# A change to a kernel

A Trainium2 kernel in raw Bass. Each change is traced through the code before it is run; then its result is given, and at the end why.

## The inputs

From the reference program:

~~~python
D_MODEL = 1024
BATCH = 1
SEQ = 256
DEPTH = 2
HEAD_DIM = 64
MLA_HEADS = D_MODEL // 2 // HEAD_DIM
MLA_NOPE = 64
MLA_ROPE = 32
MLA_QK = MLA_NOPE + MLA_ROPE
MLA_V = HEAD_DIM
Q_LORA = 3 * D_MODEL // 8
KV_LORA = D_MODEL // 4
ROPE_THETA = 10000.0
Q_BLOCK = 128
DIL_HEADS = D_MODEL // 2 // HEAD_DIM
DIL_HD = HEAD_DIM
DIL_PATTERNS = ((128, 1), (512, 4), (2048, 16))
DIL_Q_BLOCK = 64
N_BUCKETS = 32
MAX_DIST = 1024
MIX_WIDTH = MLA_HEADS * MLA_V + DIL_HEADS * DIL_HD
IN_SPLITS = (Q_LORA, KV_LORA, MLA_ROPE, DIL_HEADS * DIL_HD, DIL_HEADS * DIL_HD, DIL_HEADS * DIL_HD)
IN_WIDTH = sum(IN_SPLITS)
D_FF = 2816
CONV_W = 3
EPS = 1e-6
GRID_W = 64
CTX_LEN = 256
ATTN_W = D_MODEL // 2
N_Q_HEADS = ATTN_W // HEAD_DIM
N_KV_HEADS = max(1, N_Q_HEADS // 4)
GQA_GROUP = N_Q_HEADS // N_KV_HEADS
KV_W = N_KV_HEADS * HEAD_DIM
ROPE_AXIS_DIM = HEAD_DIM // 2
FOURIER_W = D_MODEL // 4
FOURIER_GROUPS = 4
FOURIER_GROUP_DIM = FOURIER_W // FOURIER_GROUPS
HYENA_BANDS = 16
def setup_inputs(seed=0):
    out = dict(first_inputs(seed))
    for name, value in second_inputs(seed + 1).items():
        if name != "x":
            out[name + "_2"] = value
    return out
def setup_inputs(seed=0):
    import zlib
    import numpy as np
    out = dict(_drawn_inputs(seed))
    spreads = {}
    factors = {'attn_norm': 7.655,
     'g_cq': 8.0,
     'g_ckv': 8.0,
     'g_mla_q': 8.0,
     'g_mla_k': 8.0,
     'g_dil_q': 8.0,
     'g_dil_k': 8.0,
     'conv_b': 5.238,
     'g_pre_mix_2': 3.54,
     'g_post_mix_2': 16.594,
     'g_post_ffn_2': 20.339,
     'g_q_2': 8.0,
     'g_k_2': 8.0,
     'b_hy_conv_2': 30.431,
     'hy_b1_2': 6.263,
     'hy_fr1_2': 8.0,
     'hy_b2_2': 4.174,
     'hy_fr2_2': 8.0,
     'b_ffn_conv_2': 7.129,
     'g_pre_ffn_2': 3.62}
    for name, (base, spread) in spreads.items():
        noise = np.random.default_rng([zlib.crc32(name.encode()), seed]).standard_normal(out[name].shape)
        drawn = base * np.exp(spread * noise) if base else spread * noise
        out[name] = jnp.asarray(drawn.astype(out[name].dtype))
    for name, factor in factors.items():
        out[name] = (out[name] * factor).astype(out[name].dtype)
    return out
~~~

## The kernel

This version passes the check below. Parts that the changes do not touch are left out, as marked.

~~~python
from contextlib import ExitStack
import numpy as np
import concourse.bass as bass
from concourse import mybir
F32 = mybir.dt.float32
I32 = mybir.dt.int32
FR = mybir.dt.float32r
ALU = mybir.AluOpType
ACT = mybir.ActivationFunctionType
AX_X = mybir.AxisListType.X
P = 128
SEQ, D, L = 256, 1024, 2
KD = D // P
NT = SEQ // P
HEADS, HD, MQK, ROPE = 8, 64, 96, 32
QL, KVL = 384, 256
DFF = 2816
NJ = DFF // P
# ... lines 19 to 39 left out
COL = {}
_at = 0
for _n, _r in COLS:
    COL[_n] = _at
    _at += _r
NCOLS = _at
NGRP = (NCOLS + P - 1) // P
# ... lines 47 to 92 left out
def build(nc, A, out, known):
# ... lines 94 to 98 left out
    with ctx:
# ... lines 100 to 102 left out
        hH, hL = hHL[:, 0, :, :], hHL[:, 1, :, :]
        wH = sb("wH", [P, PIECES, PC], FR)
        wL = sb("wL", [P, PIECES, PC], FR)
        colp = sb("colp", [P, NGRP * P])
# ... lines 107 to 126 left out
        modc = sb("modc", [P, L, 2, 48])
        mrow = sb("mrow", [P, 512])
        rowc = sb("rowc", [P, 96])
        grow = sb("grow", [96, P])
# ... lines 131 to 161 left out
        act1 = w_at(11648, NJ, SEQ)
# ... lines 163 to 177 left out
        bqT = w_at(T0 + 7168, 5, 512)
# ... lines 179 to 184 left out
        act2 = w_at(T0, NJ, 512)
# ... lines 186 to 192 left out
        first_high = sem("first_high")
        first_split = sem("first_split")
        block_done = sem("block_done")
# ... lines 196 to 202 left out
        V_full = sem("V_full")
        V_free = sem("V_free")
        S_full = sem("S_full")
        S_free = sem("S_free")
# ... lines 207 to 212 left out
        ffn_act = sem("ffn_act")
# ... lines 214 to 218 left out
        gate_cols = sem("gate_cols")
        gate_stored = sem("gate_stored")
# ... lines 221 to 271 left out
        FULL = {"V": V_full, "S": S_full}
        FREE = {"V": V_free, "S": S_free}
# ... lines 274 to 277 left out
        def mark(cat, *key, by=1):
            count[cat] = count.get(cat, 0) + by
            marks[(cat,) + key] = count[cat]
            if cat in ("V_free", "S_free"):
                marks[(cat,) + key] = marks[("n", cat[0]) + key] + 1
            return by
        def at(cat, *key):
            return known.get((cat,) + key, 1)
        def bank(kind, *key):
            n = known.get(("n", kind) + key, 0)
            return (PSV if kind == "V" else PSS)[:, n % 4, :]
        gate_dram = nc.dram_tensor("gate_scratch", [L, 3, 16, P], F32, kind="Internal").ap()
# ... lines 290 to 294 left out
        def probs(i):
            return S2[:, (i % 4) * 512:(i % 4) * 512 + 512]
        def pT(i):
            return S2[:, 2048 + (i % 4) * 512:2560 + (i % 4) * 512]
# ... lines 299 to 308 left out
        first_piece = {}
# ... lines 310 to 332 left out
        def add_out2(l, c0):
            first_piece[("b2", l), "out", c0 // 512] = len(pieces)
            w = A["w_out_2"][l]
            heads = w[0:512, c0:c0 + 512].rearrange("(g j d) n -> g d j n", g=2, d=HD)
# ... lines 337 to 344 left out
        def add_ffn(wu, wd, ph):
# ... lines 346 to 349 left out
            for j in range(0, NJ, 2):
                r = wd[j * P:(j + 2) * P, :].rearrange("(k p) n -> p k n", p=P)
# ... lines 352 to 363 stand in the diff
        HY = (2, 3, 4, 5, 0, 1)
        OUT_BLOCKS = ((4, 5), (6, 7), (0, 1), (2, 3))
        def add_mod(l, cs):
            for c in cs:
                for h in range(2):
                    add_raw(A["w_mod_2"][l, h * D // 2:(h + 1) * D // 2, :], 512 * c, 512)
# ... lines 370 to 386 left out
        for l in range(L):
            ph = ("b2", l)
            add_mod(1, MOD2[l]["start"])
            first_piece[ph, "hy"] = len(pieces)
            for m in HY[0::2]:
# ... lines 392 to 399 stand in the diff
            add_mod(1, MOD2[l]["ffn"])
            add_ffn(A["w_up_2"][l], A["w_down_2"][l], ph)
            add_mod(1, MOD2[l]["end"])
# ... lines 403 to 444 left out
        def units_block1():
            u = []
            for h in range(8):
                r = slice(64 * (h % 2), 64 * (h % 2) + 64)
                u.append(dict(scores=[(dT[r, h // 2, t * P:(t + 1) * P], dT[r, 4 + h // 2, :], slice(t * SEQ, (t + 1) * SEQ))
                                      for t in range(NT)],
                              bias=[toep[:, h, P:P + SEQ], toep[:, h, 0:SEQ]], nseg=2, half=True,
                              pv=[(dvh[:, k, h, :], t, k, k) for t in range(NT) for k in range(NT)],
                              dst=(4 + h // 2, slice(SEQ, 512))))
            for h in range(8):
                u.append(dict(scores=[(qkT[0:MQK, h, t * P:(t + 1) * P], qkT[0:MQK, 8 + h, :], slice(t * SEQ, (t + 1) * SEQ))
                                      for t in range(NT)], bias=None, nseg=2, half=False,
                              pv=[(vh[:, k, h, :], t, k, k) for t in range(NT) for k in range(NT)],
# ... lines 458 to 479 left out
        units2 = [units_block2(l) for l in range(L)]
# ... lines 481 to 488 left out
        def _(pe):
# ... lines 490 to 493 left out
            def open_(kind, *key):
                n = nth[kind]
                nth[kind] += 1
                marks[("n", kind) + key] = n
                if n >= 4:
                    pe.wait_ge(FREE[kind], n - 3)
                return (PSV if kind == "V" else PSS)[:, n % 4, :]
            def mm(o, a, b, start=True, stop=True):
                return pe.matmul(o, a, b, start=start, stop=stop, skip_group_check=True)
            def chunk():
                while freed[chunk_n[0]][0] != "pe":
                    chunk_n[0] += 1
                i = chunk_n[0]
                chunk_n[0] += 1
                pe.wait_ge(loaded[i % SLOTS], 32 * (i // SLOTS + 1))
                return slot_view(i)
# ... lines 510 to 535 left out
            def transposes(kind, key, pairs, rows=P):
                b = open_(kind, *key)
                for k, (src, cols) in enumerate(pairs):
                    ins = pe.transpose(b[0:src.shape[-1], cols], src, ident[0:rows, 0:rows])
                    if k < len(pairs) - 1:
                        settle(ins)
                ins.then_inc(FULL[kind], mark(kind + "_full", *key))
# ... lines 543 to 584 left out
            def piece_order(banks, n, tail, late=False):
                m = n - PIECES if tail else n
                for q in range(m):
                    w = piece()
                    for b in banks:
                        yield b, q, w
                    owed.append(piece_used)
                ws = []
                turns = [(i, q) for i in range(len(banks)) for q in range(m, n)]
                if late:
                    turns = [(i, q) for i in (0, 1) for q in range(m, n - 1)] + [(0, n - 1), (1, n - 1)] + turns[2 * (n - m):]
                for i, q in turns:
                    if len(ws) <= q - m:
                        ws.append(piece())
                    yield banks[i], q, ws[q - m]
                    if i == len(banks) - 1:
                        owed.append(piece_used)
            def out_steps(ph, tiles, off):
                banks = [(t, "S", open_("S", ph, "out", 0, t), 512) for t in tiles]
                for q, blocks in enumerate(OUT_BLOCKS):
                    w = piece()
                    for t, kind, b, n in banks:
# ... lines 607 to 610 left out
                        if q == KD // 2 - 1:
                            ins.then_inc(S_full, mark("S_full", ph, "out", 0, t))
# ... lines 613 to 621 stand in the diff
                        c = slice(off + t * P, off + (t + 1) * P)
                        kb = blocks[q][k] if blocks else 2 * q + k
                        ins = mm3(b[:, 0:n], (hH[:, kb, c], hL[:, kb, c]), (w[0][:, k, 0:n], w[1][:, k, 0:n]),
                                  q == 0 and k == 0, q == KD // 2 - 1 and k == 1)
                    if q == KD // 2 - 1:
                        ins.then_inc(FULL[kind], mark(kind + "_full", *key, t))
# ... lines 628 to 630 left out
            def tile_split(ntok, *key, head=None):
# ... lines 632 to 638 left out
                ins.then_inc(V_full, mark("V_full", *key))
                owed.append(piece_used)
            def attention(ph, units, l, mods, heads, outward):
                n = len(units) // 2
                turned = "V" if ph == ("b2", 1) else "S"
                for p in range(n + 2):
                    heads(p)
                    if p < n:
                        two = (2 * p, 2 * p + 1)
# ... lines 648 to 651 left out
                        for m, k in order:
                            q, ky, c = units[two[m]]["scores"][k]
                            ins = mm(b[m][:, c], q, ky)
                            if k == segs - 1:
                                ins.then_inc(FULL[kind], mark(kind + "_full", ph, "score", two[m]))
                    if p >= 2:
                        two = (2 * p - 4, 2 * p - 3)
                        pe.wait_ge(FREE[turned], at(turned + "_free", ph, "pT", two[1]))
                        b = open_("V", ph, "pv", two[1])
                        nk = NT if units[two[0]]["nseg"] == 2 else 4
                        for j in range(len(units[two[0]]["pv"])):
                            for m in (0, 1):
                                v, t, k, _ = units[two[m]]["pv"][j]
                                c = (2 * t + k) * P if nk == NT else k * P
                                ins = mm(b[64 * m:64 * m + 64, t * P:(t + 1) * P], v, pT(two[m])[:, c:c + P], start=(k == 0), stop=(k == nk - 1))
                        ins.then_inc(V_full, mark("V_full", ph, "pv", two[1]))
                    if 1 <= p <= n:
                        for i in (2 * p - 2, 2 * p - 1):
                            pe.wait_ge(probs_ready, at("probs_ready", ph, i))
                            transposes(turned, (ph, "pT", i), [(probs(i)[:, c * P:(c + 1) * P], slice(c * P, c * P + P)) for c in range(4)])
                    if p - 1 in mods:
                        modulation_col(l, mods[p - 1])
                    if p in mods:
                        modulation_row(l, mods[p])
                    if p >= n:
                        outward(p - n)
            def modulation(l, cs):
                for i in range(len(cs) + 1 if cs else 0):
                    modulation_step(l, cs, i)
# ... lines 681 to 688 left out
            def modulation_row(l, c, kind="V"):
                b = open_(kind, "modrow", l, c)
                for h in range(2):
                    w = chunk()
                    for k in range(4):
                        o = 22 + 32 * (4 * h + k) - 2 * c
                        ins = mm(b[32 * k:32 * k + 32, :], csil[:, o:o + 32], w[:, k, :], h == 0, h == 1)
                        if (h, k) != (1, 3):
                            settle(ins)
                    owed.append(used)
                ins.then_inc(FULL[kind], mark(kind + "_full", "modrow", l, c))
# ... lines 700 to 756 left out
                            tile_joint(ph, "up", j, g, head=ph + ("ffn",) if (j, g) == (0, 0) else None)
                        else:
                            tile_split(ntok, ph, "up", j, g, head=(ph + ("ffn",), 3) if (j, g) == (0, 0) else None)
# ... lines 760 to 852 left out
            for l in range(L):
                ph = ("b2", l)
                last = l == L - 1
                nt = 2 if last else 4
                ntok = nt * P
# ... lines 858 to 878 left out
                for m in HY:
                    tile_split(ntok, ph, "hy", m, head=(ph + ("mix",), 3 if l else 1) if m == HY[0] else None)
                    if m == 0:
# ... lines 882 to 888 stand in the diff
                if not last:
                    hyena_forward(1)
# ... lines 891 to 897 stand in the diff
                    b = open_("S", ph, "fl", s)
# ... lines 899 to 901 left out
                pe.wait_ge(query_heads, at("query_heads", ph))
# ... lines 903 to 908 stand in the diff
                    for f in range(2):
                        accum(b[:, f * SEQ:f * SEQ + P + 1], [(foud[:, 0, :], fg[s][:, f, 0:P + 1])])
                        accum(b[:, f * SEQ + P + 1:(f + 1) * SEQ], [(foud[:, 1, :], fg[s][:, f, P + 1:SEQ])],
# ... lines 912 to 917 stand in the diff
                    for m in range(2):
# ... lines 919 to 925 stand in the diff
                        pe.wait_ge(S_free, at("S_free", ph, "bkT"))
# ... lines 927 to 933 left out
# ... lines 934 to 939 stand in the diff
                    keep_clock("V", 9)
                to_features2(ph + ("ffn",), range(nt), MOD2[l]["ffn"], (2, 1) if last else (0, 6, 0, 2))
# ... lines 942 to 980 left out
        def ffn_products(gp, ph, ntok, act, midway=None):
# ... lines 982 to 991 left out
                gp.tensor_tensor(act[:, j, 0:ntok], cbuf(2 * j)[:, 0:ntok], cbuf(2 * j + 1)[:, 0:ntok], ALU.mult).then_inc(ffn_act, mark("ffn_act", ph, j))
# ... lines 993 to 1015 left out
        def _(gp):
            def load(o, i, cat, *key):
                gp.dma_start(o, i).then_inc(SEM[cat], mark(cat, *key, by=16))
# ... lines 1019 to 1043 left out
            for l in range(L):
# ... lines 1045 to 1076 left out
                if l < L - 1:
                    gp.wait_ge(rows_normalised, at("rows_normalised", ("b1", l, "ffn"), 1))
                    load(gain_row, A["attn_norm"][l + 1:l + 2, :].to_broadcast([P, D]), "gain_row_in", "mix", l + 1)
                ffn_products(gp, ("b1", l), SEQ, act1, (7, lambda: load_mix_rows(0)) if l == L - 1 else None)
            for l in range(L):
# ... lines 1082 to 1093 stand in the diff
                load(gg[:, 0:sides, :], rows_of(gate_dram[l, 1], sides), "gate_in", ph, "ffn")
# ... lines 1095 to 1101 left out
        def _(v):
# ... lines 1103 to 1108 left out
            def told(cat, *key):
                by = mark(cat, *key)
                newest[0], newest[1] = SEM[cat], marks[(cat,) + key]
                return by
# ... lines 1113 to 1136 left out
            def splits_to(q, ahead=PIECES - 1):
                q = same_section(q, min(q + ahead, len(pieces) - 1))
                while split_n[0] <= q:
                    p = split_n[0]
                    split_n[0] += 1
                    raw, hi, lo = piece_views(p)
                    v.wait_ge(piece_high, p + 1)
                    v.tensor_tensor(lo, raw, hi.bitcast(F32), ALU.subtract).then_inc(piece_split, told("piece_split", p))
            def split_out(dst, src, cat, *key):
                k, c = dst
                v.tensor_copy(hH[:, k, c], src).then_inc(vector_step, step())
                v.wait_ge(vector_step, steps[0])
                return v.tensor_tensor(hL[:, k, c], src, hH[:, k, c].bitcast(F32), ALU.subtract).then_inc(SEM[cat], told(cat, *key))
            def mix_columns(l):
                gcol = colp[:, COL["g_pre_mix_2"] + 8 * l:COL["g_pre_mix_2"] + 8 * l + 8].unsqueeze(1).to_broadcast([P, 2, 8])
                block_columns(modc[:, l, :, 8:16], gcol, modc[:, l, :, 0:8], l, "mix")
            def block_columns(scale, gcol, shift, l, stage_):
                a = rowc[:, 0:64].rearrange("p (d v s k) -> p d v s k", d=2, v=2, s=2)
# ... lines 1155 to 1167 stand in the diff
                v.tensor_copy(grow[0:n, :], b[0:n, 0:P])
                v.tensor_copy(shift_rows[0:64, :], b[0:64, 0:P]).then_inc(vector_step, step())
                v.wait_ge(vector_step, steps[0])
                v.tensor_tensor(shift_rows[32:64, :], b[32:64, 0:P], shift_rows[32:64, :].bitcast(F32), ALU.subtract).then_inc(V_free, told("V_free", *key))
            def gate_half(ph, what, stage_, t, h):
                kind, key, n = "SV"[h] if what == "out" else "VS"[t % 2], (ph, what, h, t) if what == "out" else (ph, what, t, h), slice(h * 512, (h + 1) * 512)
                v.wait_ge(gate_in, at("gate_in", ph, stage_))
                v.wait_ge(sum_of_squares, at("sum_of_squares", ph, "post", stage_, t, *(() if h else ("half",))))
                v.tensor_tensor(mixo[:, t, n], bank(kind, *key), gg[:, t // 2, n], ALU.mult).then_inc(FREE[kind], told(kind + "_free", *key))
# ... lines 1177 to 1305 left out
            def modulation(l, cs):
                for i in range(len(cs) + 1):
                    modulation_step(l, cs, i)
# ... lines 1309 to 1315 left out
            def modulation_row(l, c):
                v.wait_ge(V_full, at("V_full", "modrow", l, c))
                b = bank("V", "modrow", l, c)
                if (l, c) in FIRST:
                    v.tensor_copy(mrow[:, :], b).then_inc(V_free, told("V_free", "modrow", l, c))
                    return
                kind = "S" if (l, BEHIND[l, c]) in S_ROWS else "V"
                v.wait_ge(FREE[kind], at(kind + "_free", "modrow", l, BEHIND[l, c]))
                v.tensor_tensor(mrow[:, :], mrow[:, :], b, ALU.add).then_inc(V_free, told("V_free", "modrow", l, c))
# ... lines 1325 to 1337 stand in the diff
                    bn, fn = (("hy_b1_2", "hy_fr1_2"), ("hy_b2_2", "hy_fr2_2"))[part]
                    h = f"h{part + 1}"
                    v.wait_ge(V_full, at("V_full", ph, h))
                    v.tensor_scalar(ha[0:64, :], bank("V", ph, h)[0:64, 0:SEQ], col(bn, l, 64), col(fn, l, 64),
                                    ALU.add, ALU.mult).then_inc(V_free, told("V_free", ph, h))
# ... lines 1343 to 1348 left out
                        v.tensor_tensor(hfil[:, t, :], bank("V", ph, "h3", t), decay[:, t, :], ALU.mult).then_inc(V_free, told("V_free", ph, "h3", t))
# ... lines 1350 to 1365 left out
                        v.tensor_copy(KFL[l][:, f_, :, :], bank("V", ph, "KF", f_).rearrange("p (r c) -> p r c", r=2)).then_inc(V_free, told("V_free", ph, "KF", f_))
            def first_low(ph, ntok, act):
                v.wait_ge(first_high, at("first_high", ph, 0))
                v.tensor_tensor(hL[:, 0, 0:ntok], act[:, 0, 0:ntok], hH[:, 0, 0:ntok].bitcast(F32), ALU.subtract).then_inc(first_split, told("first_split", ph, 0))
            def ffn_taps(ph, ntok, wname, l):
                for j in range(NJ):
# ... lines 1372 to 1375 left out
                        mix_columns(l + 1)
# ... lines 1377 to 1385 stand in the diff
                        u = j + g * NJ
                        taps(b[g], cbuf(2 * j + g)[:, 0:ntok], ntok, col(wname, l * 132 + u), None, True).then_inc(vector_step, step())
                        k.append(steps[0])
                    for g in range(2):
                        u = j + g * NJ
                        v.wait_ge(vector_step, k[g])
                        taps(b[g], cbuf(2 * j + g)[:, 0:ntok], ntok, None, col(wname, l * 132 + 88 + u), False).then_inc(V_free, told("V_free", ph, "up", j, g))
            def ffn_taps_joint(ph, wname, l, cs=()):
# ... lines 1394 to 1400 left out
                for n in range(2 * NJ):
# ... lines 1402 to 1411 stand in the diff
# ... lines 1412 to 1428 left out
                    v.tensor_copy(colp[:, g * P:g * P + n], bank("V", "cols", g)[:, 0:n]).then_inc(V_free, told("V_free", "cols", g))
            def table_and_angles():
                v.wait_ge(V_full, at("V_full", "table"))
                v.tensor_copy(tabrow, bank("V", "table")[0:HEADS, :]).then_inc(V_free, told("V_free", "table"))
# ... lines 1433 to 1463 left out
                    v.tensor_copy(o, b[:, :].rearrange("p (h d) -> p h d", h=8)).then_inc(V_free, told("V_free", ph, "in", i, 0))
# ... lines 1465 to 1467 left out
                v.tensor_copy(lat[:, 0, 0:QL], b[:, 0:QL]).then_inc(V_free, told("V_free", ph, "in", 0, 0))
# ... lines 1469 to 1479 left out
                v.tensor_copy(qk[:, 0, 8:16, 64:96], b[:, KVL:KVL + ROPE].unsqueeze(1).to_broadcast([P, 8, ROPE])).then_inc(V_free, told("V_free", ph, "in", 1, 0))
# ... lines 1481 to 1525 left out
                        v.tensor_copy(toep[:, h, :], bank("V", "band", h)[:, 0:TOEP]).then_inc(V_free, told("V_free", "band", h))
# ... lines 1527 to 1537 left out
                v.tensor_copy(dvh[:, 0, :, :], bank("V", ph, "in", 4, 0)[:, :].rearrange("p (h d) -> p h d", h=8)).then_inc(V_free, told("V_free", ph, "in", 4, 0))
# ... lines 1539 to 1573 left out
            for l in range(L):
# ... lines 1575 to 1577 left out
                ntok = nt * P
# ... lines 1579 to 1628 left out
                    v.tensor_tensor(h2_[:, :, SEQ - 1:P - 1:-1], even, odd, ALU.subtract).then_inc(V_free, told("V_free", ph, "y", s))
                    v.wait_ge(V_free, at("V_free", ph, "y", s))
                    v.tensor_tensor(h2_, h2_, hy[:, 0:2, c], ALU.mult).then_inc(hyena_value, told("hyena_value", ph, s))
                def hyena_low(s):
# ... lines 1633 to 1635 left out
                    v.tensor_tensor(hL[:, 6:8, c], htmp.rearrange("p (a n) -> p a n", a=2), hH[:, 6:8, c].bitcast(F32), ALU.subtract).then_inc(hyena_out, told("hyena_out", ph, s))
                for i, m in enumerate(HY):
# ... lines 1638 to 1641 left out
                    c = hy[:, m, 0:ntok]
                    taps(b, c, ntok, col("w_hy_conv_2", 18 * l + m), None, True).then_inc(vector_step, step())
# ... lines 1644 to 1650 stand in the diff
                            c = slice(s * SEQ, (s + 1) * SEQ)
# ... lines 1652 to 1661 left out
                            v.tensor_copy(uT[s].rearrange("p t c -> p (t c)"), bank("V", ph, "uT", s)).then_inc(V_free, told("V_free", ph, "uT", s))
# ... lines 1663 to 1715 left out
                for t in range(nt):
                    v.wait_ge(V_full, at("V_full", ph, "bqT", t))
# ... lines 1718 to 1724 stand in the diff
                            v.wait_ge(S_free, at("S_free", ph, "fo", s))
# ... lines 1726 to 1728 left out
                    if p == 3:
                        for s in range(nt // 2):
                            c = slice(s * SEQ, (s + 1) * SEQ)
# ... lines 1732 to 1739 stand in the diff
                transition(ph, "out", "mix", ph + ("ffn",), first_piece[ph, "up"], MOD2[l]["ffn"])
                if last:
# ... lines 1742 to 1750 left out
        def _(ac):
            def copy(o, i, scale=None, bias=None):
                if bias is not None:
                    return ac.activation(o, i, ACT.Identity, scale=scale, bias=bias)
                if scale is not None:
                    return ac.activation(o, i, ACT.Copy, scale=scale)
                return ac.activation(o, i, ACT.Copy)
            split_n = [0]
            def splits_to(q, ahead=PIECES - 1):
                q = same_section(q, min(q + ahead, len(pieces) - 1))
                while split_n[0] <= q:
                    p = split_n[0]
                    split_n[0] += 1
                    raw, hi, lo = piece_views(p)
                    i = pieces[p][0]
                    if pieces[p - 1][0] != i or p == 0:
                        ac.wait_ge(loaded[i % SLOTS], 32 * (i // SLOTS + 1))
                    if p >= PIECES:
                        ac.wait_ge(piece_used, p - PIECES + 1)
                    copy(hi, raw).then_inc(piece_high, mark("piece_high", p))
# ... lines 1771 to 1837 left out
            def high_features1(ph, cs):
# ... lines 1839 to 1841 left out
                for t in range(NT):
                    c = slice(t * P, (t + 1) * P)
                    for kind, k0 in (("V", 0), ("S", 4)):
                        ac.wait_ge(FULL[kind], at(kind + "_full", ph, "hT", t))
                        copy(hH[:, k0:k0 + 4, c], bank(kind, ph, "hT", t).rearrange("p (k n) -> p k n", k=4)).then_inc(feat_high, mark("feat_high", ph, t, k0))
            def head_root(h_, x, n, cq, *key):
# ... lines 1848 to 1852 left out
                        ins = ac.activation(o[:, :, cq:], x[:, :, cq:], f, scale=1.0 / n, bias=eps_col[:, 0:1])
                ins.then_inc(head_roots, mark("head_roots", *key))
            def attention(ph, units, heads=None, early=(0, ())):
                n = len(units) // 2
                turned = "V" if ph == ("b2", 1) else "S"
# ... lines 1858 to 1864 stand in the diff
                    for i in (2 * p, 2 * p + 1) if p < n else ():
                        u = units[i]
                        g = u["nseg"]
                        w = 512 // g
                        m = (2 * i) % 16
                        if u["bias"] is not None:
                            ac.wait_ge(V_free, at("V_free", ph, "score", i))
                            src = probs(i)
                        else:
                            ac.wait_ge(row_max, at("row_max", ph, i))
                            ac.wait_ge(S_full, at("S_full", ph, "score", i))
                            src = bank("S", ph, "score", i)
                        for t in range(g):
                            ins = ac.activation(probs(i)[:, t * w:(t + 1) * w], src[:, t * w:(t + 1) * w], ACT.Exp,
                                                scale=1.0 if u["bias"] is None else -1.0, bias=mx[:, m + t:m + t + 1], accum_out=den[:, m + t:m + t + 1])
                        if u["bias"] is not None:
                            ins.then_inc(exp_done, mark("exp_done", ph, i))
                        else:
                            ins.then_inc(S_free, mark("S_free", ph, "score", i))
                    for j in (2 * p - 2, 2 * p - 1) if p >= 1 else ():
                        if j >= 4:
                            ac.wait_ge(V_full, at("V_full", ph, "pv", (j - 4) | 1))
                        if turned == "V" and p >= 2:
# ... lines 1888 to 1893 stand in the diff
                    u = j + g * NJ
                    ac.wait_ge(V_free, at("V_free", ph, "up", j, g))
                    ac.activation(cbuf(n)[:, 0:SEQ], cbuf(n)[:, SEQ:2 * SEQ], ACT.Identity, scale=col(wname, l * 132 + 44 + u),
                                  bias=col(bname, l * 44 + u)).then_inc(centre_tap, mark("centre_tap", ph, j, g))
                for j in range(NJ + 1):
# ... lines 1899 to 1902 left out
                    if ph == ("b1", L - 1) and j - 1 in FILTER_AT:
# ... lines 1904 to 1907 left out
                        if part == 2:
                            ac.wait_ge(V_free, at("V_free", ("filter", f), "h3", 1))
# ... lines 1910 to 1925 stand in the diff
                                copy(u, b[:, SEQ:2 * SEQ]).then_inc(low_half, mark("low_half", ph, j, g))
# ... lines 1927 to 2068 left out
            for l in range(L):
# ... lines 2070 to 2072 left out
                ntok = nt * P
# ... lines 2074 to 2130 left out
                for s in range(nt // 2):
                    ac.wait_ge(S_full, at("S_full", ph, "fd", s))
                    b = bank("S", ph, "fd", s)
                    copy(fy[s].rearrange("p f n -> p (f n)"), b[:, :]).then_inc(S_free, mark("S_free", ph, "fd", s))
                ac.wait_ge(S_full, at("S_full", ph, "bkT"))
                copy(bqT[:, 4, :], bank("S", ph, "bkT")).then_inc(S_free, mark("S_free", ph, "bkT"))
                for s in range(nt // 2):
                    ac.wait_ge(S_full, at("S_full", ph, "fo", s))
# ... lines 2139 to 2151 stand in the diff
                for t in range(nt):
# ... lines 2153 to 2185 left out
~~~

## The check

Each version is built for the chip and then run in the instruction-level simulator with its race detector on. The run must end, and the outputs must be finite and agree with the reference within bounds. A version can fail by a data race, a semaphore race, a deadlock, NaN or inf, wrong values, a read of memory that it has not written, or a refusal by the build. The simulator fills memory that was never written with NaN and refuses most reads of bytes that still belong to an earlier tile. The race detector takes semaphore waits and drains, with what follows from them, as order. Queue order serves between TensorE's matmuls and transposes, except in the row-tile case below; on another engine it does not order a compute instruction's write after an earlier compute instruction's read, whatever the distance. It also counts as data races, when nothing orders them, two engines on one PSUM bank and 32-partition quadrant, reads included; two matmuls from different row tiles of one tiling mode into one bank and quadrant; and two Pool instructions in which different Q7 cores both read or both write the same 16 partitions, the cores being counted from each operand's start partition. A wait on an engine's compute instruction covers its earlier compute instructions. Most reads of SBUF or PSUM bytes last written under another tensor's name are refused, padding included.

## Change 1, to the kernel above

~~~diff
--- before.py
+++ after.py
@@ -352,12 +352,12 @@
                 halves = [(slice(k, k + 1), slice(0, D)) for k in range(2)]
                 add_split(2, D, [(halves[k], r[:, k:k + 1, :]) for k in range(2)], halves)
         MOD1 = [{"start": [], "pairs": {0: 0, 2: 1, 4: 2, 6: 3}, "ffn": [4]},
-                {"start": [5], "pairs": {0: 6, 2: 7, 4: 8, 6: 9, 8: 10}, "ffn": [11]}]
+                {"start": [5], "pairs": {0: 6, 2: 7, 4: 8, 5: 9, 7: 10}, "ffn": [11]}]
         CONTEXT_AT = {11: 2, 13: 3}
-        MOD2 = [{"start": [0], "heads": [], "pairs": {0: 1, 1: 2, 2: 3, 3: 4, 5: 5, 6: 6, 7: 7, 9: 9, 10: 11}, "ffn": [8], "end": [10]},
-                {"start": [], "heads": [], "pairs": {}, "ffn": [], "end": []}]
-        TURNED = [[(0, 1, 2, 3), (4,), (5, 6, 7, 8, 9, 10), (11,)], [(0, 1, 2, 3, 4, 5, 6, 7, 9, 11), (8,), (10,)]]
-        LAST = {(l, g[-1]): (g[0], g[-1] + 1) for l in range(L) for g in TURNED[l]}
+        MOD2 = [{"start": [0], "heads": [], "pairs": {0: 1, 2: 2, 4: 3, 6: 4, 8: 5}, "ffn": [8], "end": [10]},
+                {"start": [], "heads": [6], "pairs": {0: 7, 1: 9, 3: 11}, "ffn": [], "end": []}]
+        TURNED = [[(0, 1, 2, 3), (4,), (5, 6, 7, 8, 9, 10), (11,)], [(0, 1, 2, 3, 4, 5), (8,), (10,), (6, 7, 9, 11)]]
+        LAST = {(l, g[-1]): [c for c in g] for l in range(L) for g in TURNED[l]}
         FIRST = {(l, g[0]) for l in range(L) for g in TURNED[l]}
         BEHIND = {(l, c): b for l in range(L) for g in TURNED[l] for b, c in zip(g, g[1:])}
         S_ROWS = {(0, 5), (1, 0)}
@@ -392,8 +392,8 @@
                 add_tiles(kt_cols(A["w_in_2"][l], D + m * P, P), kt_cols(A["w_in_2"][l], D + (m + 1) * P, P))
             add_cols(A["w_in_2"][l], 0, 512, ph, "q")
             add_cols(A["w_in_2"][l], 512, 512, ph, "kvf")
+            add_mod(1, MOD2[l]["heads"])
             add_raw(A["w_fourier_2"][l], 0, FOW)
-            add_mod(1, MOD2[l]["heads"])
             add_mod(1, MOD2[l]["pairs"].values())
             add_out2(l, 0)
             add_out2(l, 512)
@@ -613,9 +613,12 @@
                     owed.append(piece_used)
                     yield q
             def project_split(tiles, ns, key, kinds="VS", off=0, tail=False, head=None, blocks=None):
-                banks = [(t, kinds[t % 2], open_(kinds[t % 2], *key, t), n) for t, n in zip(tiles, ns)]
-                for bank_, q, w in piece_order(banks, KD // 2, tail):
-                    t, kind, b, n = bank_
+                opened = {}
+                for bank_, q, w in piece_order([(t, kinds[t % 2], n) for t, n in zip(tiles, ns)], KD // 2, tail):
+                    t, kind, n = bank_
+                    if q == 0:
+                        opened[t] = open_(kind, *key, t)
+                    b = opened[t]
                     if head:
                         have_rows(head, t, 2 * q)
                     for k in range(2):
@@ -882,7 +885,7 @@
                         for s in range(nt // 2):
                             hyena_columns(s)
                 hyena_forward(0)
-                project_split(range(nt), [512] * nt, (ph, "q"))
+                project_split((1, 0, 3, 2)[0:nt], [512] * nt, (ph, "q"))
                 pe.wait_ge(gate_cols, at("gate_cols", l, "ffn"))
                 transposes("V", (ph, "gates"), [(rowc[:, :], slice(0, P))])
                 hyena_back(0)
@@ -891,7 +894,6 @@
                 project_split(range(4), [512] * nt + [256] * (4 - nt), (ph, "kvf"))
                 if not last:
                     hyena_back(1)
-                wf = chunk()
                 for s in range(nt // 2):
                     for t in range(NT):
                         pe.wait_ge(FREE["VS"[t]], at("VS"[t] + "_free", ph, "kvf", 2 * s + t))
@@ -903,6 +905,8 @@
                 for t in range(nt):
                     transposes("V", (ph, "bqT", t), [(bqk[:, t, 2 * k:2 * k + 2, :].rearrange("p a b -> p (a b)"),
                                                       slice(k * P, k * P + P)) for k in range(4)])
+                for c in MOD2[l]["heads"]:
+                    modulation_row(1, c)
                 for s in range(nt // 2):
                     pe.wait_ge(S_free, at("S_free", ph, "fl", s))
                     b = open_("S", ph, "fd", s)
@@ -912,6 +916,7 @@
                               "S" if f else None, (ph, "fd", s))
                 pe.wait_ge(key_heads, at("key_heads", ph))
                 transposes("S", (ph, "bkT"), [(bqk[:, t, 8:10, :].rearrange("p a b -> p (a b)"), slice(t * P, t * P + P)) for t in range(4)])
+                wf = chunk()
                 for s in range(nt // 2):
                     pe.wait_ge(S_free, at("S_free", ph, "fd", s))
                     b = open_("S", ph, "fo", s)
@@ -919,7 +924,6 @@
                         accum(b[:, m * SEQ:(m + 1) * SEQ], [(wf[:, k, m * P:(m + 1) * P], fy[s][:, k, :]) for k in range(2)],
                               "S" if m else None, (ph, "fo", s))
                 owed.append(used)
-                modulation(1, MOD2[l]["heads"])
                 def queries(p):
                     if p == 0:
                         pe.wait_ge(V_free, at("V_free", ph, "bqT", nt - 1))
@@ -934,6 +938,9 @@
                 attention(ph, units2[l], 1, MOD2[l]["pairs"], queries, branches_out)
                 pe.wait_ge(V_free, at("V_free", ph, "pv", len(units2[l]) - 1))
                 next(steps)
+                if last:
+                    pe.wait_ge(gate_cols, at("gate_cols", l, "late"))
+                    transposes("V", (ph, "late"), [(rowc[:, :], slice(0, P))])
                 next(steps)
                 project_split(range(nt), [512] * nt, (ph, "out", 1), "VV", tail=True, blocks=OUT_BLOCKS)
                 if last:
@@ -1082,12 +1089,20 @@
                 ph = ("b2", l)
                 sides = 1 if l == L - 1 else 2
                 gp.wait_ge(V_free, at("V_free", ph, "gates"))
-                load(gate_dram[l, 0:2, :, :].rearrange("w k p -> (w k) p"), grow[64:96, :], "gate_stored", ph)
-                load(gate_dram[l, 2, :, :], grow[0:16, :], "gate_stored", ph)
+                if l < L - 1:
+                    load(gate_dram[l, 0:2, :, :].rearrange("w k p -> (w k) p"), grow[64:96, :], "gate_stored", ph)
+                    load(gate_dram[l, 2, :, :], grow[0:16, :], "gate_stored", ph)
+                else:
+                    load(gate_dram[l, 0, :, :], grow[64:80, :], "gate_stored", ph)
                 gp.wait_ge(gate_stored, at("gate_stored", ph))
                 if l:
                     gp.wait_ge(residual_updated, at("residual_updated", ("b2", l - 1), "ffn", 3))
                 load(gg[:, 0:sides, :], rows_of(gate_dram[l, 0], sides), "gate_in", ph, "mix")
+                if l == L - 1:
+                    gp.wait_ge(V_free, at("V_free", ph, "late"))
+                    load(gate_dram[l, 2, :, :], grow[0:16, :], "gate_stored", ph, "late")
+                    load(gate_dram[l, 1, :, :], grow[80:96, :], "gate_stored", ph, "late")
+                    gp.wait_ge(gate_stored, at("gate_stored", ph, "late"))
                 gp.wait_ge(hyena_out, at("hyena_out", ph, sides - 1))
                 load(gain_rows[:, 0:sides, :], rows_of(gate_dram[l, 2], sides), "gain_rows_in", l, "ffn")
                 gp.wait_ge(residual_updated, at("residual_updated", ph, "mix", 2 * sides - 1))
@@ -1155,13 +1170,14 @@
                 for d in range(2):
                     v.scalar_tensor_tensor(a[:, d, 0, :, :], scale, 1.0, gcol, ALU.add, ALU.mult)
                     v.tensor_copy(a[:, d, 1, :, :], shift).then_inc(gate_cols, told("gate_cols", l, stage_))
-            def other_columns(l):
+            def ffn_columns(l, stage_):
                 gcol = colp[:, COL["g_pre_ffn_2"] + 8 * l:COL["g_pre_ffn_2"] + 8 * l + 8].unsqueeze(1).to_broadcast([P, 2, 8])
-                block_columns(modc[:, l, :, 32:40], gcol, modc[:, l, :, 24:32], l, "ffn")
-                for w, post in enumerate(("g_post_mix_2", "g_post_ffn_2")):
-                    gcol = colp[:, COL[post] + 8 * l:COL[post] + 8 * l + 8].unsqueeze(1).to_broadcast([P, 2, 8])
-                    v.tensor_tensor(rowc[:, 64 + 16 * w:80 + 16 * w].rearrange("p (s k) -> p s k", s=2), modc[:, l, :, 24 * w + 16:24 * w + 24], gcol,
-                                    ALU.mult).then_inc(gate_cols, told("gate_cols", l, "ffn"))
+                block_columns(modc[:, l, :, 32:40], gcol, modc[:, l, :, 24:32], l, stage_)
+            def gate_columns(l, w, stage_):
+                post = ("g_post_mix_2", "g_post_ffn_2")[w]
+                gcol = colp[:, COL[post] + 8 * l:COL[post] + 8 * l + 8].unsqueeze(1).to_broadcast([P, 2, 8])
+                v.tensor_tensor(rowc[:, 64 + 16 * w:80 + 16 * w].rearrange("p (s k) -> p s k", s=2), modc[:, l, :, 24 * w + 16:24 * w + 24], gcol,
+                                ALU.mult).then_inc(gate_cols, told("gate_cols", l, stage_))
             def take_rows(n, *key):
                 v.wait_ge(V_full, at("V_full", *key))
                 b = bank("V", *key)
@@ -1325,13 +1341,17 @@
             def modulation_col(l, c):
                 if (l, c) not in LAST:
                     return
-                a, z = LAST[l, c]
+                g = LAST[l, c]
+                cuts = [0] + [i for i in range(1, len(g)) if g[i] != g[i - 1] + 1] + [len(g)]
                 v.wait_ge(V_full, at("V_full", "modcol", l, c))
                 m = COL["b_mod_2"] + 48 * l
-                v.tensor_tensor(modc[:, l, :, 4 * a:4 * z].rearrange("p v (c k) -> p v c k", k=4),
-                                bank("V", "modcol", l, c)[:, 0:96].rearrange("p (k c v) -> p v c k", k=4, v=2)[:, :, a:z, :],
-                                colp[:, m + 4 * a:m + 4 * z].rearrange("p (c k) -> p c k", k=4).unsqueeze(1).to_broadcast([P, 2, z - a, 4]),
-                                ALU.add).then_inc(V_free, told("V_free", "modcol", l, c))
+                for i, j in zip(cuts, cuts[1:]):
+                    a, z = g[i], g[j - 1] + 1
+                    ins = v.tensor_tensor(modc[:, l, :, 4 * a:4 * z].rearrange("p v (c k) -> p v c k", k=4),
+                                          bank("V", "modcol", l, c)[:, 0:96].rearrange("p (k c v) -> p v c k", k=4, v=2)[:, :, a:z, :],
+                                          colp[:, m + 4 * a:m + 4 * z].rearrange("p (c k) -> p c k", k=4).unsqueeze(1).to_broadcast([P, 2, z - a, 4]),
+                                          ALU.add)
+                ins.then_inc(V_free, told("V_free", "modcol", l, c))
             def hyena_filter(l, part):
                 ph = ("filter", l)
                 if part < 2:
@@ -1377,9 +1397,9 @@
                     if j == 3:
                         take_rows(64, ("b2", l + 1), "rows")
                     for g in range(2):
-                        splits_to(first_piece[ph, "up"] + 2 * j + g)
                         if (j, g) == (NJ - 1, 1):
                             first_low(ph, ntok, act2)
+                        splits_to(first_piece[ph, "up"] + 2 * j + g)
                         v.wait_ge(V_full, at("V_full", ph, "up", j, g))
                         b.append(bank("V", ph, "up", j, g))
                         v.wait_ge(centre_tap, at("centre_tap", ph, j, g))
@@ -1402,10 +1422,10 @@
                     j, g = divmod(n, 2)
                     if g == 0 and ph == ("b1", L - 1) and j in FILTER_AT:
                         hyena_filter(*FILTER_AT[j])
+                    if n == 2 * NJ - 1:
+                        first_low(ph, SEQ, act1 if ph[0] == "b1" else act2)
                     splits_to(first_piece[ph, "up"] + n)
                     u = cbuf(n)[:, SEQ:2 * SEQ]
-                    if n == 2 * NJ - 1:
-                        first_low(ph, SEQ, act1 if ph[0] == "b1" else act2)
                     v.wait_ge(low_half, at("low_half", ph, j, g))
                     v.tensor_tensor(u, u, bank("V", ph, "up", j, g)[:, 0:SEQ], ALU.add).then_inc(V_free, told("V_free", ph, "up", j, g))
                     if n:
@@ -1644,7 +1664,10 @@
                     v.wait_ge(vector_step, steps[0])
                     taps(b, c, ntok, None, col("w_hy_conv_2", 18 * l + 12 + m), False).then_inc(V_free, told("V_free", ph, "hy", m))
                     if i == 1:
-                        other_columns(l)
+                        if not last:
+                            ffn_columns(l, "ffn")
+                            gate_columns(l, 1, "ffn")
+                        gate_columns(l, 0, "ffn")
                     if m == 5:
                         v.wait_ge(V_free, at("V_free", ph, "hy", 5))
                         for s in range(nt // 2):
@@ -1718,7 +1741,8 @@
                     b = bank("V", ph, "bqT", t)
                     v.tensor_copy(bqT[:, 0:4, t * P:(t + 1) * P], b[:, :].rearrange("p (k n) -> p k n", k=4)).then_inc(V_free, told("V_free", ph, "bqT", t))
                 hyena_low(0 if last else 1)
-                modulation(1, MOD2[l]["heads"])
+                for c in MOD2[l]["heads"]:
+                    modulation_row(1, c)
                 def queries(p):
                     if p == 1:
                         for s in range(nt // 2):
@@ -1732,8 +1756,14 @@
                             v.wait_ge(fourier_sum, at("fourier_sum", ph, s))
                             v.wait_ge(fourier_high, at("fourier_high", ph, s))
                             v.tensor_tensor(hL[:, 4:6, c], fsum[:, s, :, :], hH[:, 4:6, c].bitcast(F32), ALU.subtract).then_inc(fourier_out, told("fourier_out", ph, s))
-                attention(ph, units2[l], 1, MOD2[l]["pairs"], queries, early=(first_piece[ph, "out", 0], (2, 3, 4) if last else (11, 12, 13)))
+                attention(ph, units2[l], 1, MOD2[l]["pairs"], queries, early=(first_piece[ph, "out", 0], (7, 8, 9) if last else (11, 12, 13)))
+                if last:
+                    ffn_columns(l, "late")
+                    gate_columns(l, 1, "late")
                 splits_to(first_piece[ph, "out", 0] + 3)
+                if last:
+                    v.wait_ge(gate_stored, at("gate_stored", ph))
+                    take_rows(96, ph, "late")
                 for t in range(nt):
                     gate_half(ph, "out", "mix", t, 0)
                 splits_to(first_piece[ph, "out", 1] + 3, 0)
@@ -1858,7 +1888,7 @@
                 for p in range(n + 1):
                     if heads and p in (2, 3):
                         heads(p - 2)
-                    if p in early[1]:
+                    if p < n and p in early[1]:
                         splits_to(early[0], p - early[1][0])
                     if turned == "V" and p == 1:
                         ac.wait_ge(V_free, at("V_free", ph, "bqT", 1))
@@ -1888,6 +1918,8 @@
                             ac.wait_ge(V_free, at("V_free", ph, "pv", 2 * p - 3))
                         ac.wait_ge(FULL[turned], at(turned + "_full", ph, "pT", j))
                         copy(pT(j), bank(turned, ph, "pT", j)).then_inc(FREE[turned], mark(turned + "_free", ph, "pT", j))
+                    if p == n and p in early[1]:
+                        splits_to(early[0], p - early[1][0])
             def ffn_centre(ph, ntok, wname, bname, l):
                 def centre(n):
                     j, g = divmod(n, 2)
@@ -1910,16 +1942,14 @@
                             ac.activation(habs[:, :, :], hfil[:, :, :], ACT.Abs).then_inc(filter_abs, mark("filter_abs", ("filter", f)))
                     if j < NJ:
                         for g in range(2):
+                            if (j, g) == (NJ - 1, 1):
+                                ac.wait_ge(ffn_act, at("ffn_act", ph, 0))
+                                ac.wait_ge(block_done, at("block_done", ph, 0))
+                                copy(hH[:, 0, 0:ntok], (act1 if ph[0] == "b1" else act2)[:, 0, 0:ntok]).then_inc(first_high, mark("first_high", ph, 0))
                             splits_to(first_piece[ph, "up"] + 2 * j + g)
                             if j >= 4 and g == 0:
                                 ac.wait_ge(ffn_act, at("ffn_act", ph, j - 4))
-                            if (j, g) != (NJ - 1, 1):
-                                ac.wait_ge(V_full, at("V_full", ph, "up", j, g))
-                            else:
-                                ac.wait_ge(ffn_act, at("ffn_act", ph, 0))
-                                ac.wait_ge(block_done, at("block_done", ph, 0))
-                                copy(hH[:, 0, 0:ntok], (act1 if ph[0] == "b1" else act2)[:, 0, 0:ntok]).then_inc(first_high, mark("first_high", ph, 0))
-                                ac.wait_ge(V_full, at("V_full", ph, "up", j, g))
+                            ac.wait_ge(V_full, at("V_full", ph, "up", j, g))
                             b = bank("V", ph, "up", j, g)
                             if ntok == SEQ:
                                 u = cbuf(2 * j + g)[:, SEQ:2 * SEQ]
@@ -2139,13 +2169,11 @@
                     b = bank("S", ph, "fo", s).rearrange("p (f n) -> p f n", f=2)
                     copy(fsum[:, s, :, 0:SEQ:P], b[:, :, 0:P + 1:P])
                     copy(fraw[:, s, :, :], b).then_inc(S_free, mark("S_free", ph, "fo", s))
-                if last:
-                    splits_to(first_piece[ph, "out", 0])
                 def fourier_columns(i):
                     for s in range(nt // 2 if i == 0 else 0):
                         ac.wait_ge(fourier_sum, at("fourier_sum", ph, s))
                         copy(hH[:, 4:6, s * SEQ:(s + 1) * SEQ], fsum[:, s, :, :]).then_inc(fourier_high, mark("fourier_high", ph, s))
-                attention(ph, units2[l], fourier_columns, (first_piece[ph, "out", 0], () if last else (11, 12)))
+                attention(ph, units2[l], fourier_columns, (first_piece[ph, "out", 0], (7, 8) if last else (11, 12)))
                 splits_to(first_piece[ph, "out", 0], 1)
                 load_table(ACT.Sqrt)
                 splits_to(first_piece[ph, "out", 0] + 3)
~~~

### Trace

1. Hunks in order.
 - MOD1/MOD2/TURNED/LAST: modulation columns 6, 7, 9, 11 of layer 1 move into block 2's last layer; LAST holds the whole group.
 - Chunk order: `heads` go ahead of `w_fourier_2`.
 - `project_split`: banks open lazily at q == 0.
 - PE: query tiles in order 1, 0, 3, 2; `wf = chunk()` moved; `modulation_row` for heads; `late` transposes of `rowc`.
 - gp: gate stores split into two parts for the last layer.
 - Vector: `ffn_columns`/`gate_columns`, `modulation_col` in runs, `first_low` before `splits_to`, heads row, `early` (7, 8, 9), `late` `take_rows`.
 - Scalar: early splits at p == n, `first_high` earlier, an early split removed.

2. Columns per chunk. Chunk c gives `modc` 4c to 4c+4. The mix columns need 0:16, so c = 0..3; mix gate 16:24, c = 4, 5. Both groups come from layer 0's run (0..5), turned at c = 5 with p = 8. The FFN shift 24:32 is c = 6, 7, the scale 32:40 is c = 8, 9, and the FFN gate is c = 10, 11. Chunks 8 and 10 come at layer 0's `ffn` and `end`; 6, 7, 9, 11 come in layer 1. `ffn_columns(l, "late")` stands after the vector attention, where modcol 11 has been taken, so every column has a writer first.

3. `modulation_col` with g = (6, 7, 9, 11): cuts are [0, 2, 3, 4], giving runs 6:8, 9:10 and 11:12. Columns 8 and 10 are not overwritten. Only the last of the three adds frees the bank, and a wait on it covers the earlier ones. Legal: one PSUM input and one SBUF input each.

4. Chunk order. Pieces: heads (6), fourier, pairs (7, 9, 11), then out. PE takes `modulation_row(1, 6)`, then `wf`, then the rows in attention. The two orders agree.

5. Lazy opening. Does any tile reach its matmul unopened? For each bank q == 0 comes in the plain loop, before `turns`. Query order 1, 0, 3, 2 opens S for 1, 3 and V for 0, 2, so the order inside each kind is as before.

6. Late gates. For l = 1 the first `gates` transpose reads `rowc` 0:96; 80:96 holds layer 0's values, which are finite, and only rows 64:80 are stored. Is `rowc` rewritten too early? The vector reached `take_rows` after `V_full` of `gates`, so PE's read has ended. `grow` is rewritten after `v.wait_ge(gate_stored, at("gate_stored", ph))`, which orders the DMA read before it. gp waits for the first 16 before issuing the next two stores, so the counts stay unambiguous. PE's `late` wait needs the vector's `gate_cols`, issued ahead of `splits_to(... + 3)`; no cycle appears.

7. Early splits. Layer 1 has `early` at 7, 8, 9 on the vector and 7, 8 on Scalar. With 16 units n = 8 (the units' lines are left out), so Scalar does 7 before its exps and 8 after its last copies, then goes on to + 3 after attention. The vector's later split waits for `piece_high`, which Scalar produces without needing it back. `first_high` and `first_low` move together; each waits for its own data and no new cycle shows.

8. The V ring in the last layer's attention. There `turned = "V" if ph == ("b2", 1)`, so V banks are freed by two engines: pT by Scalar, pv and modulation by the vector. Before, `pairs` was empty in this layer; now it is {0: 7, 1: 9, 3: 11}. PE's V openings are: modrow 6, modrow 7 (p = 0), pT0, pT1, modrow 9 (p = 1), pv1, pT2, pT3 (p = 2), pv3, pT4, pT5, modrow 11 (p = 3), pv5, pT6, pT7, modcol 11 (p = 4).
`mark` gives a free the value n + 1, so V_free must be incremented in opening order for its thresholds to mean anything.

9. Does modrow 6 or 7 overtake or lag? Scalar at p = 0 waits for `row_max` of units 0 and 1, which follows the vector's `modulation_row(1, 6)`. At p = 1 it waits for `row_max` of 2 and 3 before its pT0 copy; a vector loop that takes row 7 in its turn p = 0 precedes that. These two can be ordered.

10. Modrow 9. Let its number be N: modrow 7 is N-3, pT0 N-2, pT1 N-1. PE's `open_` waits only for V_free >= N-3, which covers numbers up to N-4, modrow 6. So PE may fill modrow 9 while pT0 and pT1 are not yet copied. The vector then waits for `V_full` of modrow 9 and for `FREE[kind]` of BEHIND[1, 9] = 7, value N-2. Neither requires Scalar's frees of pT0 or pT1. Its `told("V_free", ...)` can therefore come ahead of Scalar's increments.

11. Who is misled? For pv1 PE executes `pe.wait_ge(FREE[turned], at(turned + "_free", ph, "pT", two[1]))`, value N. Up to modrow 7 the count is N-2; it reaches N by pT0 plus pT1, or by pT0 plus modrow 9. In the second case PE reads `pT(1)` before Scalar's copy. That is one wait which different increments can meet.
Scalar's guards are `V_free` of bqT 1 at p = 1 and `V_free` of pv 2p-3 at p >= 2. They order pv against pT, since pv's matmul already follows the pT frees. No printed guard orders a modulation row after pT.

12. The same happens for modrow 11 after pT4, pT5, and for modcol 11 after pT6, pT7: neither `modulation_row` nor `modulation_col` has a wait for a pT free. The vector's attention loop is left out; a wait there on Scalar's pT frees would close this. Its natural waits (the exps' S_free) precede Scalar's pT copies of the same turn and would not serve.

13. Weighing. Chunk order, column coverage, late gates and splits hold. The first fault met is the V_free counter in the last layer, incremented by vector and Scalar without an order once modulation rows stand between the pT banks. The detector should report the semaphore; a data race on `pT` is the second reading, and a hidden wait in the vector loop is the way to a pass. The forecast is a semaphore race.

Verdict before the run: it fails with a semaphore race (chance of passing: 32 in 100).

### Result

The version failed with a semaphore race.

~~~text
SemaphoreRace: PE (I-7584) waits for semaphore $113 V_free >= 325, which can be met by DVE (I-13590) (incremented it to 323), Activation (I-16628) (incremented it to 324), Activation (I-16630) (incremented it to 325) and also by DVE (I-13590) (incremented it to 323), Activation (I-16628) (incremented it to 324), DVE (I-13608) (incremented it to 326): on hardware the wait may pass after either.
~~~

## Trying a fix

Steps 10 and 11 found it: 323 is DVE's row 7, 324 and 325 Activation's pT0 and pT1, 326 DVE's row 9. PE must wait for the turn's pT frees before opening modulation banks. Scalar's `bqT` guard must move to row 7, now the last free before pT0.

~~~diff
--- before.py
+++ after.py
@@ -673,4 +673,6 @@
                             pe.wait_ge(probs_ready, at("probs_ready", ph, i))
                             transposes(turned, (ph, "pT", i), [(probs(i)[:, c * P:(c + 1) * P], slice(c * P, c * P + P)) for c in range(4)])
+                    if turned == "V" and p >= 1 and (p in mods or p - 1 in mods):
+                        pe.wait_ge(V_free, at("V_free", ph, "pT", 2 * p - 1))
                     if p - 1 in mods:
                         modulation_col(l, mods[p - 1])
@@ -1892,5 +1894,5 @@
                         splits_to(early[0], p - early[1][0])
                     if turned == "V" and p == 1:
-                        ac.wait_ge(V_free, at("V_free", ph, "bqT", 1))
+                        ac.wait_ge(V_free, at("V_free", "modrow", 1, 7))
                     for i in (2 * p, 2 * p + 1) if p < n else ():
                         u = units[i]
~~~

The vector frees row 9, row 11 and column 11 only after `V_full`, which now follows PE's wait on pT1, pT5 and pT7. Those increments therefore follow the ones counted. The Scalar wait puts row 7 before pT0. The main risk is a deadlock: Scalar's copies need that turn's `row_max`, so the left-out vector loop must issue it before taking the modulation row, which is likely. A second fault may also be hidden. Chance of passing: 69 in 100.

The patched version passed the check.

The pass bears out the cause and shows no deadlock. The patch cures the fault. It also makes PE wait at p = 2, where likely no bank is opened (`modulation_col` is left out), and PE may no longer fill row 9 while the copies of pT0 and pT1 run. The text before the run says that Scalar's guard "must move"; no run tested that hunk alone, and left-out `row_max` order may have sufficed. The patched version was not run on a chip.

## Why change 1 failed

The rule: increments that a `>=` wait did not count are safe when they are ordered after that wait or after the increments it counted. PE's filling order gives neither, since modrow 9 needs only `V_full` and the vector's own free of row 7. In the passing kernel layer 1 had `"pairs": {}`, so no row shared the ring there, and Scalar waited for the pv frees.

A chip could be harmed: the code lets PE read `pT(1)` before its copy lands. Not run.

The trace in hindsight. Steps 10 and 11 decided it. One false detail: step 2's "turned at c = 5 with p = 8". The row is at p = 8, but `if p - 1 in mods` turns the column at p = 9; the conclusion stands. Step 7's "16 units n = 8" rests on left-out lines, as it says. Steps 9 and 12 guess at the left-out vector loop; the result settles that no wait there orders the row behind both pT frees at the pair reported. Step 12's later places, modrow 11 and modcol 11, are not separately reported; the patched version puts PE's wait ahead of them too. It also moves the `bqT` guard that step 11 names to row 7, so it does not show whether step 9's order held by itself. Steps 3 to 7 are consistent with the patched version, which keeps those edits.

To carry over. When work is added between PSUM banks of one ring whose frees come from two engines, check for each wait on the counter that every increment it does not count is ordered after that wait or after the increments it counts, since a count threshold does not say who incremented. PE's filling order and its `n - 3` wait do not by themselves give that order.
